# Per-step weighting granularity in the streamed softmax-mixture loop: splitting step 1 into two groups of heads

A Trainium2 kernel in Tile, reviewed for correctness before it was run.

## The reference

~~~python
import numpy as np
def setup_inputs():
    batch, seq, vocab = 32, 128, 4096
    num_heads = 4
    return {
        "logits": np.random.randn(batch, seq, num_heads, vocab).astype(np.float32),
        "prior": np.random.randn(batch, seq, num_heads).astype(np.float32),
    }
def reference(logits: np.ndarray, prior: np.ndarray) -> np.ndarray:
    prior_probs = np.exp(prior - prior.max(axis=-1, keepdims=True))
    prior_probs = prior_probs / prior_probs.sum(axis=-1, keepdims=True)
    softmax = np.exp(logits - logits.max(axis=-1, keepdims=True))
    softmax = softmax / softmax.sum(axis=-1, keepdims=True)
    mixture = np.sum(prior_probs[..., None] * softmax, axis=2)
    return mixture.astype(np.float32)
import numpy as _np_drawn
_drawn = setup_inputs
def setup_inputs():
    _np_drawn.random.seed(118628612)
    return _drawn()
~~~

## The kernel before

This version passed the check below.

~~~python
from contextlib import ExitStack
import concourse.bass as bass
import concourse.tile as tile
from concourse import bass_utils, mybir
from concourse._compat import with_exitstack
FP32 = mybir.dt.float32
AF = mybir.ActivationFunctionType
ALU = mybir.AluOpType
AX = mybir.AxisListType
def early_transfers(nc):
    blocks = nc.main_func.blocks
    def of(block, engine, opcode):
        return next(
            (i for i in block.instructions if i.engine == engine and i.opcode == opcode), None
        )
    for engine in (mybir.EngineType.SP, mybir.EngineType.Activation):
        body = next(b for b in blocks[1:] if of(b, engine, "DMACopy"))
        ins = of(body, engine, "DMACopy")
        assert not ins.sync_info.on_wait
        body.instructions.remove(ins)
        drain = of(blocks[0], engine, "Drain")
        blocks[0].instructions.insert(blocks[0].instructions.index(drain), ins)
@with_exitstack
def kernel_body(
    ctx: ExitStack,
    tc: tile.TileContext,
    logits: bass.AP,
    prior: bass.AP,
    out: bass.AP,
):
    nc = tc.nc
    nc.at_finalize(early_transfers)
    B, S, H, V = logits.shape
    assert prior.shape == (B, S, H)
    assert out.shape == (B, S, V)
    P = 128
    J = 2
    R = P * J
    G = B * S // R
    U = G * J
    assert G * R == B * S and G <= 32 and H == 4
    lg = logits.rearrange("b s h v -> (b s) h v").rearrange("(g p j) h v -> g j p h v", p=P, j=J)
    ov = out.rearrange("b s v -> (b s) v").rearrange("(g p j) v -> g j p v", p=P, j=J)
    pv = prior.rearrange("b s h -> (b s) h").rearrange("(g r) h -> g r h", r=R)
    cpool = ctx.enter_context(tc.tile_pool(name="cpool", bufs=1))
    psum = ctx.enter_context(tc.tile_pool(name="psum", bufs=1, space=bass.MemoryType.PSUM))
    before = {}
    def only(ins, *keep):
        for k in keep:
            tc.add_manual_dep(
                ins.ins,
                k.ins.name,
                mybir.DependencyInfo(mybir.DependencyClass.Sync, mybir.DependencyReason.DATA),
                reason="all that this instruction waits for",
            )
        tc.declare_no_dep(
            ins.ins,
            group="loop",
            keep=[k.ins for k in keep] + before.get(ins.ins.engine, []),
            reason="covered by the waits that are kept",
        )
        tc.add_to_no_dep_group("loop", ins.ins)
        before[ins.ins.engine] = [ins.ins]
        return ins
    ltile = cpool.tile([P, 2, H, V], FP32, name="ltile")
    loads = {}
    exps = {}
    adds = {}
    stores = {}
    def load(u):
        if u == 0 or u >= U - 3:
            cuts = (0, 2, 3, 4) if u == U - 1 else (0, 2, 4)
        else:
            cuts = (0, H)
        for h, to in zip(cuts, cuts[1:]):
            ld = nc.sync.dma_start(
                out=ltile[:, u % 2, h:to], in_=lg[u // J, u % J, :, h:to, :]
            )
            if u >= 2:
                only(ld, adds[u - 2, 0] if h == 0 else exps[u - 2, to - 1])
            else:
                only(ld)
            for k in range(h, to):
                loads[u, k] = ld
    def store(u, acc, eng, lo=0, hi=V):
        st = eng.dma_start(out=ov[u // J, u % J, :, lo:hi], in_=acc[:, lo:hi])
        stores[u] = only(st, adds[u, H - 1])
    pr = cpool.tile([G, R, H], FP32, name="pr")
    pn = cpool.tile([32, H, R], FP32, name="pn")
    pmax = cpool.tile([G, R], FP32, name="pmax")
    pp = cpool.tile([P, J, H, 32], FP32, name="pp")
    dsum = cpool.tile([P, U, H], FP32, name="dsum")
    rden = cpool.tile([P, U, H], FP32, name="rden")
    coeff = cpool.tile([P, U, H], FP32, name="coeff")
    ebuf1 = cpool.tile([P, V], FP32, name="ebuf1")
    ebuf2 = psum.tile([P, V], FP32, name="ebuf2")
    ebuf3 = cpool.tile([P, V], FP32, name="ebuf3")
    obuf = cpool.tile([P, 2, V], FP32, name="obuf")
    with tc.manual_schedule():
        load(0)
        nc.scalar.dma_start(out=pr, in_=pv)
        load(1)
        nc.gpsimd.memset(pn, 0.0)
        nc.vector.reduce_max(pmax, pr, axis=AX.X)
        nc.vector.tensor_sub(pr, pr, pmax.unsqueeze(2).to_broadcast([G, R, H]))
        nc.scalar.activation(pr, pr, AF.Exp)
        nc.vector.reduce_sum(pmax, pr, axis=AX.X)
        nc.vector.reciprocal(pmax, pmax)
        nc.vector.tensor_mul(
            pn[0:G].rearrange("g h r -> g r h"), pr, pmax.unsqueeze(2).to_broadcast([G, R, H])
        )
        pq = pn.rearrange("g h (p j) -> g j h p", j=J)
        for t in range(P // 32):
            nc.vector.transpose(pp[32 * t : 32 * (t + 1)], pq[:, :, :, 32 * t : 32 * (t + 1)])
        for u in range(U):
            bufd = u < U - 2
            lt = ltile[:, u % 2]
            acc = obuf[:, u % 2] if bufd else lt[:, 0]
            es = (lt[:, 0], ebuf1, ebuf2, ebuf3) if bufd else [lt[:, h] for h in range(H)]
            ppu = pp[:, u % J, :, u // J]
            def exp(h, *keep):
                ex = nc.scalar.activation(
                    es[h], lt[:, h], AF.Exp, accum_out=dsum[:, u, h : h + 1]
                )
                keep = (loads[u, h],) + keep
                if bufd and h and u:
                    keep += (adds[u - 1, h],)
                exps[u, h] = only(ex, *keep)
            def weigh(h, n, *keep):
                rc = nc.vector.reciprocal(rden[:, u, h : h + n], dsum[:, u, h : h + n])
                only(rc, exps[u, h + n - 1])
                mul = nc.gpsimd.tensor_mul(
                    coeff[:, u, h : h + n], rden[:, u, h : h + n], ppu[:, h : h + n]
                )
                return only(mul, rc, *keep)
            def add(h, mul, lo=0, hi=V):
                if h == 0:
                    st = nc.vector.tensor_scalar(
                        out=acc[:, lo:hi], in0=es[h][:, lo:hi], scalar1=coeff[:, u, h : h + 1],
                        scalar2=None, op0=ALU.mult,
                    )
                    adds[u, h] = only(st, mul)
                else:
                    st = nc.vector.scalar_tensor_tensor(
                        out=acc[:, lo:hi], in0=es[h][:, lo:hi], scalar=coeff[:, u, h : h + 1],
                        in1=acc[:, lo:hi], op0=ALU.mult, op1=ALU.add,
                    )
                    adds[u, h] = only(st, mul, adds[u, h - 1])
            free = (stores[u - 2],) if bufd and u >= 2 else ()
            m = H if u < U - 4 else 2
            for h in range(H):
                if h == 2 and 0 < u < U - 3:
                    store(u - 1, obuf[:, (u - 1) % 2], nc.scalar)
                exp(h, *(free if m == H and h == H - 1 else ()))
                if (h + 1) % m:
                    continue
                g = h + 1 - m
                mul = weigh(g, m, *(free if m < H and g == 0 else ()))
                for k in range(g, h + 1):
                    n = 2 if u == U - 1 and k == H - 1 else 1
                    w = V // n
                    for c in range(n):
                        add(k, mul, c * w, (c + 1) * w)
                        if n > 1:
                            store(u, acc, nc.sync, c * w, (c + 1) * w)
            if u + 2 < U:
                load(u + 2)
            if u == U - 3:
                store(u - 1, obuf[:, (u - 1) % 2], nc.sync)
                store(u, acc, nc.sync)
            elif u == U - 2:
                store(u, acc, nc.sync)
_INS = ['logits', 'prior']
_OUTS = [((32, 128, 4096), 'float32')]
def kernel(**inputs):
    import numpy as _np
    import concourse.bacc as _bacc
    import concourse.tile as _tile
    from concourse import mybir as _mybir
    from concourse.bass_utils import run_bass_kernel_spmd as _run
    nc = _bacc.Bacc("TRN2", target_bir_lowering=False, num_devices=1)
    arrays, args = {}, []
    for name in _INS:
        a = _np.ascontiguousarray(inputs[name])
        if a.dtype.kind in "iu":
            a = a.astype(_np.int64)
        arrays[f"in_{name}_dram"] = a
        args.append(nc.dram_tensor(f"in_{name}_dram", a.shape, _mybir.dt.from_np(a.dtype), kind="ExternalInput").ap())
    for i, (shape, dtype) in enumerate(_OUTS):
        dt = _mybir.dt.from_np(_np.dtype(dtype))
        args.append(nc.dram_tensor(f"out_{i}_dram", shape, dt, kind="ExternalOutput").ap())
    with _tile.TileContext(nc) as tc:
        kernel_body(tc, *args)
    r = _run(nc, [arrays], core_ids=[0])
    got = tuple(r.results[0][f"out_{i}_dram"] for i in range(len(_OUTS)))
    return got[0]
~~~

## The change

The kernel streams 32 row blocks through a two-slot load buffer, exponentiates four heads per block, and accumulates the prior-weighted mixture. Until now only the last four steps computed their coefficients in pairs of heads; every other step waited for all four row sums first. The change gives step 1 the paired form as well. The Vector engine can then start on its first two heads while the Scalar engine still works on the last two, and the slot is freed for the next load sooner.

~~~diff
--- before.py
+++ after.py
@@ -146,9 +146,9 @@
                         in1=acc[:, lo:hi], op0=ALU.mult, op1=ALU.add,
                     )
                     adds[u, h] = only(st, mul, adds[u, h - 1])
             free = (stores[u - 2],) if bufd and u >= 2 else ()
-            m = H if u < U - 4 else 2
+            m = 2 if u == 1 or u >= U - 4 else H
             for h in range(H):
                 if h == 2 and 0 < u < U - 3:
                     store(u - 1, obuf[:, (u - 1) % 2], nc.scalar)
                 exp(h, *(free if m == H and h == H - 1 else ()))
~~~

## The check

The check is the build for the chip, then a run in the instruction-level simulator with its race detector on. The run must end, and the outputs must be finite and agree with the reference within bounds. The ways it can end:

A. it passes
B. a data race: two accesses to the same memory (SBUF, PSUM or DRAM) that nothing orders, a PSUM bank conflict among them
C. a semaphore race: a wait that different increments can meet, or an increment or clear that is not ordered with a wait and can change what the wait sees
D. deadlock or hang: instructions wait on each other for ever, whether the build finds the cycle, the simulator stops, or the run times out
E. NaN or inf turns up in an output or on the way
F. wrong values: finite, but they differ from the reference by more than the check allows
G. a read of memory that was never written or still holds another tile's data, or an access out of bounds
H. the build refuses the kernel: no space, an operand or instruction that the hardware rules do not allow, or a check of the builder such as low-precision accumulation
I. the chip stops the program with an error

## The review, before the run

With these shapes G = 16, U = 32, H = 4. The new line `m = 2 if u == 1 or u >= U - 4 else H` changes only step 1. Its `bufd` is true and its `free` is empty. Tile's own dependencies among loop instructions are dropped by `declare_no_dep`, so the kept waits, plus what they imply, and the waits for reuse of a hardware-DMA semaphore order the loop.

**Load slot `ltile[:, 1]`, the least trusted place.** `load(1)` fills it, `exp(0..3)` of step 1 read it, and `add(0)` of step 1 reads head 0, which was exponentiated in place. `load(3)`, issued at the end of step 1, overwrites it.

For u = 3, `cuts` is `(0, H)`, so one DMA writes all four heads. Its only kept wait is `only(ld, adds[u - 2, 0] if h == 0 else exps[u - 2, to - 1])`, which here is `adds[1, 0]`.

With m = 4 that single wait was enough. `add(0)` waits on `mul`, `mul` on `rc`, and `rc` on `exps[1, 3]`, so all four reads had finished.

With m = 2 the first group calls `weigh(0, 2)`, whose reciprocal waits on `exps[u, h + n - 1]` = `exps[1, 1]`. `adds[1, 0]` now implies only exps 0 and 1. `exps[1, 2]` and `exps[1, 3]` come later on the Scalar queue, and `load(3)` waits for neither while it overwrites heads 2 and 3.

Other paths that might order them:
- The earlier SP instruction `load(2)` waits only on `adds[0, 0]`.
- `store(0)` on the Scalar queue precedes `exp(2)` of step 1, so it cannot show that exp is done.
- In Vector order, `rc` for heads 2–3, which does wait on `exps[1, 3]`, comes after `adds[1, 0]`.
- `load(3)` is about the seventh DMA, so reuse of one of eight hardware-DMA semaphores should not add a wait, and no earlier DMA completes as a consequence of these exps.

Rough timing: after `store(0)` is issued, two activations of 4096 elements take about 3.7 µs each. `add(0)` is an fp32 single-source op at two elements per cycle, about 2.2 µs. So `adds[1, 0]` can finish before `exps[1, 3]` has even begun. The 8 MiB `load(2)` probably still occupies the DMA engines then, so the bytes may land late and the values may come out right. The Trainium skill's page on DMA says position in a queue does not order completion, so that backlog is no ordering.

The existing paired steps do not have this hole. `load(30)` is cut `(0, 2, 4)` and its second piece waits on `exps[28, 3]`. `load(31)` is cut `(0, 2, 3, 4)` and waits on `exps[29, 2]` and `exps[29, 3]`. `u == 3` does not get that cut.

**Checked and found safe.**
- `obuf[:, 1]`: step 1 is its first use, so the empty `free` is right. Step 3 waits on `stores[1]` through `exp(3)`.
- `obuf[:, 0]`: step 2 still has m = 4 and waits on `stores[0]` in its last exp, before any add.
- `ebuf1`, PSUM `ebuf2`, `ebuf3`: each exp of step 1 with h ≥ 1 keeps `adds[0, h]`, and step 2 keeps `adds[1, h]`. No bank is read and written together.
- `load(2)` into slot 0: step 0 keeps m = 4, so `adds[0, 0]` still covers its four exps.
- `dsum`, `rden`, `coeff`: separate columns per step and head; each pair is written before it is read.
- `pp`: its transposes precede the reciprocals on the Vector queue.
- Deadlock: `store(0)` waits on `adds[0, 3]`, which needs nothing from step 1. No cycle.
- Arithmetic, shapes, dtypes and space are unchanged; pairing does not alter the sums.
- Semaphores are generated from the kept dependencies; no manual counts change.

The open write-after-read on heads 2 and 3 of slot 1 is what a race detector should report.

A 5%, B 89%, C 1%, D 1%, E 0.5%, F 2%, G 0.5%, H 0.5%, I 0.5%.

Forecast: B.

## The result

The version failed with a data race.

~~~text
RaceCondition: Single-core race (core 0)
WRITE(ltile_61) without proper synchronization with prior op READ(ltile_61) which is Activation instruction #10, but this WRITE is only synchronized with Activation instructions through #8. The current op is SDMA packets on HWDGE queue of SP (qSPDynamicHW) engines 0,1,2,3,4,5,6,7,8,9,10,11,12,13,14,15 (#4 on engine 0).
Prior Instruction I-108 : ACT Activation out=[dt.float32@ebuf2_70_set:[[4096, 128], [1, 4096]], dt.float32@dsum_66_set+6:[[128, 128], [1, 1]]] in=[dt.float32@ltile_61_set+24576:[[32768, 128], [1, 4096]], 0, 1, 0] func=ActivationFunctionType.Exp 
Current Instruction I-114 :  SP DMACopy wait:S[DVE_49]>=16 out=[dt.float32@ltile_61_set+16384:[[32768, 128], [1, 16384]]] in=[dt.float32@in_logits_dram_set+4210688:[[32768, 128], [1, 16384]]] queue=qSPDynamicHW mode=Copy oob_is_err=True cce_op=AluOpType.bypass single_packet=False ant_dge_precooked=True  update:S[DMAHW6_49]+=16
~~~

## The repair

A later version passed the same check. Against the failing version:

~~~diff
--- before.py
+++ after.py
@@ -77,7 +77,7 @@
                 out=ltile[:, u % 2, h:to], in_=lg[u // J, u % J, :, h:to, :]
             )
             if u >= 2:
-                only(ld, adds[u - 2, 0] if h == 0 else exps[u - 2, to - 1])
+                only(ld, *([adds[u - 2, 0]] if h == 0 else []), *([exps[u - 2, to - 1]] if h or u == 3 else []))
             else:
                 only(ld)
             for k in range(h, to):
~~~

## Why

The fault is a write-after-read on the second slot of `ltile`. The step-1 exp reads heads 2 and 3 there, and `load(3)` refills the slot without waiting for those reads.

The message can be tied to the loop by its offsets:
- The prior read is at `ltile_61_set+24576`. One slot is 4 × 4096 = 16384 elements per partition, so this is slot 1, head 2. It writes `dsum_66_set+6`, and 6 = 1·4 + 2. The instruction is the exp of step 1, head 2.
- The write starts at `ltile_61_set+16384` and covers 16384 elements, so all four heads of slot 1. Its source offset is 4210688 = 256·16384 + 16384, which is g = 1, j = 1. That is `load(3)`.
- Its only printed wait is `S[DVE_49]>=16`. In code order the Vector engine has nine setup instructions (five arithmetic, four transposes), one reciprocal and four adds for step 0, then the first reciprocal of step 1 and its head-0 add. That add is the sixteenth, `adds[1, 0]`.

The wait comes from `only(ld, adds[u - 2, 0] if h == 0 else exps[u - 2, to - 1])`. For u = 3 `cuts` is `(0, H)`, so there is one piece, h is 0, and the exps branch is never taken. The load depends on what `adds[1, 0]` implies.

With `m` = 4 the reciprocal before that add waited on `exps[1, 3]`, and all four reads were implied. The new `m = 2 if u == 1 or u >= U - 4 else H` makes the first reciprocal wait on `exps[1, 1]` instead.

The message says the write is synchronized with Activation instructions through #8, while the read is #10. Counting from one along the Scalar queue (the prior load, the prior exp, four exps of step 0, two of step 1, `store(0)`) puts `exps[1, 1]` at 8 and `exps[1, 2]` at 10. The printed numbers fit that count.

Nothing else closes the gap. `declare_no_dep` removed the dependency that Tile would have kept. The previous SP instruction, `load(2)`, waits on `adds[0, 0]`, which says nothing of step 1.

The repair changes one line. The part `*([exps[u - 2, to - 1]] if h or u == 3 else [])` makes `load(3)` also wait on `exps[1, 3]`. That exp follows `exps[1, 2]` on the Scalar engine, so the one wait covers both heads. `adds[1, 0]` is still kept and covers the Vector read of head 0.

This is a real ordering edge, so it cures the race and does not merely silence the check. For every other u the rewritten expression yields the same waits as before. The repair leaves the new line with `m` and the coefficient code as they were; the stores, `obuf` and the `ebuf` buffers have no part in the fault.

Steps 28 and 29, the already paired steps whose slots are refilled, were safe because those refills are cut: for `load(30)` and `load(31)` the later pieces wait on exps of the heads they overwrite.

The evidence shows missing order, not damaged data. No output values are printed for the failing version. The message names head 2; that head 3 is equally unordered follows from the code. Whether the split of step 1 still gains time with the added wait is not shown.

## On a chip

It could do harm: if the refill lands before the two exps have read, heads 2 and 3 of step 1 would be computed from step 3's logits, giving wrong numbers with no error. In practice `load(3)` probably queues behind the 8 MiB of `load(2)` and may arrive late enough, but nothing enforces that. This rests on the code and on the Trainium skill's "DMA: Bandwidth & Descriptors", which has semaphore waits happen on the issuing sequencer before dispatch; no chip run is shown.

## The review in hindsight

The review was right in both letter and place. The step that decided it was to ask what the one kept wait of `load(3)` implies under each value of `m`: "`adds[1, 0]` now implies only exps 0 and 1." The tool confirms this with a write synchronized through Activation #8 against a read at #10.

A second useful step was the comparison with the late paired steps. Their loads are cut into pieces that wait on the later exps, and "`u == 3` does not get that cut." The repair adds a wait of that kind, on `exps[1, 3]`, without the cut.

The review also kept timing apart from ordering: it noted that the backlog of `load(2)` might hide the damage and did not count that as safety. Its remark that reuse of a hardware-DMA semaphore "should not add a wait" was left as a likelihood. The printed instruction bears it out, since `S[DVE_49]>=16` is its only printed wait. No real flaw is seen.

## What to carry to other kernels

Where a kernel drops automatic dependencies and keeps one wait to stand for several, list what that wait implies, and redo the list whenever a group size upstream changes. Splitting a step so that its first result appears sooner also weakens every wait that used that first result as proof that the whole step was done. For each buffer refill, check that the kept waits cover the last reader of every region it overwrites, on every engine that reads it. If an existing special case already uses the split form, look for the extra waits that go with it.
